# A change to a kernel

A Trainium2 kernel in raw Bass. Each change is traced through the code before it is run; then its result is given, and at the end why.

## The inputs

From the reference program:

~~~python
D_MODEL = 1024
BATCH = 1
SEQ = 256
DEPTH = 2
N_EVEN = (DEPTH + 1) // 2
N_ODD = DEPTH // 2
A_WIDTH = D_MODEL // 2
A_HEADS = 4
A_HEAD_DIM = A_WIDTH // A_HEADS
MLSTM_CHUNK = 128
CONV_WIDTH = 5
B_WIDTH = D_MODEL - A_WIDTH
B_GROUPS = 4
B_GROUP_DIM = B_WIDTH // B_GROUPS
SGU_CHUNK = 128
AB_IN = 4 * A_WIDTH + 4 * A_HEADS + 2 * B_WIDTH
C_HEADS = 16
C_NOPE = 64
C_ROPE = 32
C_V = 64
Q_LORA = 384
KV_LORA = 256
C_IN = Q_LORA + KV_LORA + C_ROPE
ROPE_BASE = 10000.0
Q_BLOCK = 128
D_FF = 4 * D_MODEL
EPS = 1e-6
DEPTH_2 = 1
N_HEADS = 16
HEAD_DIM = D_MODEL // N_HEADS
N_MIXERS = 2
CHUNK = 64
LEFT_CHUNKS = 8
BAND = (LEFT_CHUNKS + 1) * CHUNK
REL_CLIP = 128
N_REL = (CHUNK - 1) + REL_CLIP + 1
D_FF_2 = int(math.ceil(D_MODEL * 8 / 3 / 256) * 256)
N_A_LAYERS = (DEPTH_2 + N_MIXERS - 1) // N_MIXERS
RMS_EPS = 1e-6
_drawn_inputs = setup_inputs
def setup_inputs(seed=0):
    out = dict(first_inputs(seed))
    for name, value in second_inputs(seed + 1).items():
        if name != "x":
            out[name + "_2"] = value
    return out
def setup_inputs(seed=0):
    import zlib
    import numpy as np
    out = dict(_drawn_inputs(seed))
    spreads = {}
    factors = {'ab_norm': 2.903,
     'ab_head_g': 7.141,
     'ab_v_g': 7.022,
     'ab_bs': 7.614,
     'c_norm': 8.0,
     'c_q_g': 8.0,
     'c_kv_g': 8.0,
     'g_pre_mix_2': 3.263,
     'g_post_mix_2': 3.514,
     'g_pre_ffn_2': 3.67,
     'g_post_ffn_2': 4.847}
    for name, (base, spread) in spreads.items():
        noise = np.random.default_rng([zlib.crc32(name.encode()), seed]).standard_normal(out[name].shape)
        drawn = base * np.exp(spread * noise) if base else spread * noise
        out[name] = __import__('jax').numpy.asarray(drawn.astype(out[name].dtype))
    for name, factor in factors.items():
        out[name] = (out[name] * factor).astype(out[name].dtype)
    return out
~~~

## The kernel

This version passes the check below. Parts that the changes do not touch are left out, as marked.

~~~python
import math
from contextlib import ExitStack
import concourse.bass as bass
import numpy as np
from concourse import mybir
F32 = mybir.dt.float32
F32R = mybir.dt.float32r
I32 = mybir.dt.int32
ALU = mybir.AluOpType
ACT = mybir.ActivationFunctionType
AX = mybir.AxisListType
P = 128
D = 1024
KB = D // P
S = 256
TB = S // P
PIECE = 2048
RING = 3
EPS = 1e-6
NEG = -1.0e30
A_W, A_H, A_D, TAPS = 512, 4, 128, 5
PAD = (TAPS - 1) // 2
B_W, B_G = 512, 4
C_H, C_NOPE, C_ROPE, C_V = 16, 64, 32, 64
C_QK = C_NOPE + C_ROPE
# ... lines 26 to 28 left out
CH = 256
D_FF = 4096
FC = D_FF // CH
H2, HD2, CHUNK = 16, 64, 64
# ... lines 33 to 37 left out
P_QK, P_VA, P_VB, P_U, P_OA, P_AOUT = 0, 4, 6, 8, 10, 12
# ... lines 39 to 41 left out
P_UKV = P_UQ + 3
P_COUT = P_UKV + 2
P_FFN1 = P_COUT + 4
P_V2 = P_FFN1 + 2 * FC
P_QK2 = P_V2 + 4
P_O2 = P_QK2 + 8
P_GLU = P_O2 + 4
PIECES = P_GLU + 3 * GC
# ... lines 50 to 55 stand in the diff
VECS = 69 + TAPS * KB
JOBS = {}
for _name, _n, _w in [("ab0", 1, D), ("ab1", 1, D), ("vb", 8, 128), ("ha", 8, 128), ("ffn00", 1, D), ("ffn01", 1, D),
                      ("c0", 1, D), ("c1", 1, D), ("cq0", 1, Q_LORA), ("ckv0", 1, KV_LORA),
# ... lines 60 to 62 left out
    JOBS[_name] = (sum(v[1] for v in JOBS.values()), _n, _w)
JOB_AT = {name: i for i, name in enumerate(JOBS)}
SS_ACT = ["ab0", "ab1", "ffn00", "ffn01", "c0", "c1", "cq0", "ckv0", "cq1", "ckv1", "ffn10", "ffn11", "fin0", "fin1",
          "pre0", "pre1", "pm0", "pm1", "glu0", "glu1", "pf0", "pf1"]
# ... lines 67 to 73 stand in the diff
PI_2 = float(np.float32(round((TWO_PI - PI_1) * 2 ** 20) / 2 ** 20))
PI_3 = TWO_PI - PI_1 - PI_2
ROUND = 1.5 * 2.0 ** 23
PI_IN = 3.1415925
def build(nc, d, out):
    ctx = ExitStack()
    with ctx:
        def sb(name, shape, dt=F32):
            return ctx.enter_context(nc.sbuf_tensor(name, shape, dt))
        def sem(name):
            return ctx.enter_context(nc.semaphore(name))
        psum = ctx.enter_context(nc.psum_tensor("psum", [P, 8, 512], F32))
# ... lines 86 to 89 left out
        xn = sb("xn", [P, TB, D])
        h_hi = sb("h_hi", [P, KB, S], F32R)
        h_lo = sb("h_lo", [P, KB, S], F32R)
# ... lines 93 to 95 left out
        g_hi = sb("g_hi", [P, 3, 2 * S], F32R)
        g_lo = sb("g_lo", [P, 3, 2 * S], F32R)
# ... lines 98 to 109 left out
        n_stat = sum(v[1] for v in JOBS.values())
# ... lines 111 to 120 left out
        rel_t = sb("rel_t", [H2, N_REL])
# ... lines 122 to 174 left out
        qfT = cc(C_H, S)
        v_tok = cc(TB, D)
        prob = cc(2, 2 * S)
        probT = cc(2, 2 * S)
# ... lines 179 to 181 left out
        nmax = cc(2, C_H)
        psm = cc(2, C_H)
        pinv = cc(2, C_H)
# ... lines 185 to 189 left out
        v2 = c2(TB, D)
        s2 = c2(2, 3 * P)
        prob2 = c2(2, 3 * P)
        probT2 = c2(2, 3 * P)
        nmax2 = c2(2, H2)
        psm2 = c2(2, H2)
        pinv2 = c2(2, H2)
# ... lines 197 to 232 left out
        xn_ready = sem("xn_ready")
        turned = sem("turned")
        h_hi_ready = sem("h_hi_ready")
        h_lo_ready = sem("h_lo_ready")
# ... lines 237 to 283 left out
        evac_vc1 = sem("evac_vc1")
        evac_q = sem("evac_q")
# ... lines 286 to 293 stand in the diff
        w_in = d["ab_w_in"][0].rearrange("(k p) n -> p k n", p=P)
        w_uv0 = 4 * A_W + 4 * A_H
        def rows_of(w, k0, k1):
            return w.rearrange("(k p) n -> p k n", p=P)[:, k0:k1, :]
        def cols_of(w, k0, k1, c0, c1):
            return w.rearrange("(k p) n -> p k n", p=P)[:, k0:k1, c0:c1]
# ... lines 300 to 303 left out
        for first, c0 in ((P_VA, 1024), (P_OA, 1536), (P_U, w_uv0), (P_VB, w_uv0 + B_W)):
            for j in range(2):
                SRC[first + j] = cols_of(ab_w, 4 * j, 4 * j + 4, c0, c0 + 512)
        for first, w in ((P_AOUT, d["ab_w_out"][0]), (P_COUT, d["c_w_out"][0]), (P_O2, d["w_o_2"][0])):
            for j in range(4):
                rows = PAIRS[T_AMIX][j] if first == P_AOUT else j
                SRC[first + j] = rows_of(w, 2 * rows, 2 * rows + 2)
        for j, (k0, k1) in enumerate(((0, 3), (3, 6), (6, 8))):
            SRC[P_CIN + j] = rows_of(c_w, k0, k1)
# ... lines 313 to 316 left out
        for j in range(8):
            c0 = (j % 2) * D + (j // 2) * CH
            SRC[P_QK2 + j] = cols_of(qkv, 0, KB, c0, c0 + CH)
# ... lines 320 to 326 left out
        def part(t, n, a):
            w = width(n)
            return t[:, n % RING, 0:w].rearrange("p (a b) -> p a b", a=a)
        def views(n, t, is_raw):
# ... lines 331 to 335 left out
            else:
                w = w.rearrange("p (k v h e) -> p v k h e", k=2, h=8, v=2)
# ... lines 338 to 343 stand in the diff
            c = VEC[name] + i
            return cols[:, c:c + 1]
        def gain(t, k):
            if t == T_AB:
                return col("ab_norm", k)
            if t == T_AMIX:
# ... lines 350 to 354 left out
            if t == T_LAT:
# ... lines 356 to 376 left out
        def _(sp):
# ... lines 378 to 434 left out
            for tb in range(TB):
                for half in range(2):
                    cs = slice(half * 512, (half + 1) * 512)
# ... lines 438 to 441 left out
        def _(pool):
            steps = [0]
            def step(ins):
                steps[0] += 1
                ins.then_inc(pool_step, 1)
                pool.wait_ge(pool_step, steps[0])
# ... lines 448 to 453 left out
            def rms(name):
                c0, n, w = JOBS[name]
# ... lines 456 to 459 left out
                step(pool.tensor_scalar(msq[:, c0:c0 + n], ssq[:, c0:c0 + n], 1.0 / w, EPS, ALU.mult, ALU.add))
                power = mone[:, :] if name in SQUARED else mhalf[:, 0:n]
                pool.tensor_tensor(rstd[:, c0:c0 + n], msq[:, c0:c0 + n], power, ALU.pow)\
# ... lines 463 to 476 left out
            pool.dma_start(rel_dram.ap(), rel_ext[:, :].unsqueeze(1).to_broadcast([H2, P, EXT])).then_inc(rel_stored, 16)
            for name in ("ffn00", "ffn01", "c0", "c1", "cq0", "ckv0", "cq1", "ckv1"):
                rms(name)
            pool.wait_ge(krT_ready, 1)
            pool.tensor_copy(kfT[C_NOPE:C_QK, 0:C_H, :],
# ... lines 482 to 488 stand in the diff
                    pool.dma_start(fin_row, d["final_norm"].partition_broadcast(P)).then_inc(rows2_loaded, 16)
                    pool.dma_start(pm_row, d["g_post_mix_2"][0].partition_broadcast(P)).then_inc(rows2_loaded, 16)
# ... lines 491 to 497 left out
        def _(act):
            steps = [0]
            def step(ins):
                steps[0] += 1
                ins.then_inc(act_step, 1)
                act.wait_ge(act_step, steps[0])
            def hi(n):
                if n >= PIECES:
                    return
                act.wait_ge(arrived[n % RING], 16 * (n // RING + 1))
                if n >= RING:
                    act.wait_ge(piece_used, n - RING + 1)
                for dst, src in zip(views(n, w_hi, False), views(n, raw, True)):
                    ins = act.activation(dst, src, ACT.Copy)
                ins.then_inc(hi_ready, 1)
            def hi_loop(n0, i):
                slot = n0 % RING
                act.wait_ge(arrived[slot], 16 * (n0 // RING + 1) + 32 * i)
                act.wait_ge(piece_used, n0 - RING + 1 + 6 * i)
                act.activation(w_hi[:, slot, :], raw[:, slot, :], ACT.Copy).then_inc(hi_ready, 1)
# ... lines 518 to 529 stand in the diff
                    act.wait_ge(ss_act, sums[0])
                sums[0] += 1
                act.activation(junk[:, 0:src.shape[-1]], src, ACT.Square, scale=scale,
# ... lines 533 to 537 left out
            def row_out(n, b):
                act.wait_ge(row_spread, n + 1)
                act.activation(r_row[:, :], bank(b)[:, 0:S], ACT.Copy).then_inc(row_ready, 1)
# ... lines 541 to 546 left out
            act.activation(cols[:, 0:KB], bank(0)[:, 0:KB], ACT.Copy).then_inc(cols_ready, 1)
            act.wait_ge(cols_ready, 1)
            turn(T_AB)
            act.wait_ge(arrived[0], 16)
            for c in range(2):
                cs = slice(c * PIECE // 2, (c + 1) * PIECE // 2)
                act.activation(w_hi[:, 0, cs], raw[:, 0, cs], ACT.Copy).then_inc((hi_half, hi_ready)[c], 1)
            act.wait_ge(gw_loaded, 16)
            act.activation(gw_hi[:, :, :], gw_raw[:, :, :], ACT.Copy).then_inc(gw_hi_ready, 1)
# ... lines 556 to 558 left out
            hi(1)
            hi(2)
            act.wait_ge(vecs_turned, 2)
            act.activation(wsT[:, :, :], bank(1).rearrange("p (g t) -> p g t", g=B_G), ACT.Copy)
            act.activation(cols[:, KB:], bank(3)[:, KB:VECS], ACT.Copy).then_inc(cols_ready, 1)
# ... lines 564 to 572 left out
            for j in range(4):
                hi(P_QK + j + RING)
            act.wait_ge(rstd_ready, JOB_AT["ab1"] + 1)
            hi(P_VA + RING)
# ... lines 577 to 585 left out
            act.activation(a_col[:, :, :], tc[:, 0], ACT.Copy).then_inc(gcols_ready, 1)
# ... lines 587 to 597 left out
            def decay_of(u):
# ... lines 599 to 604 left out
                at = back * A_H + h
# ... lines 606 to 633 left out
            def ffn(first, hb, t, jobs, x_at):
# ... lines 635 to 637 left out
                def hidden(c, r, n_w1):
# ... lines 639 to 643 left out
                    act.activation(g_hi[:, r, :], g_act[:, r, :], ACT.Square).then_inc(g_hi_ready, 1)
                hidden(0, 0, first)
                hi(first + RING)
                def chunk(c, j, i):
                    n = first + 1 + 2 * j
                    hidden(c + 1, (j + 1) % 3, n + 6 * i)
                    if isinstance(i, int):
                        hi(n + 6 * i + RING)
                        hi(n + 6 * i + 1 + RING)
# ... lines 653 to 661 left out
            turn(T_C)
            hi(P_CIN + RING - 1)
            squares_x(("c0", "c1"), X_AT["c"])
            act.wait_ge(rstd_ready, JOB_AT["c1"] + 1)
            for j in range(2):
                hi(P_CIN + j + RING)
            for tb in range(TB):
# ... lines 669 to 672 left out
                for name, c0, w in (("cq", 0, Q_LORA), ("ckv", Q_LORA, KV_LORA)):
                    squares(bank(2 * tb, 2)[:, c0:c0 + w], JOBS[f"{name}{tb}"][0], rs(f"c{tb}"))
            turn(T_LAT)
            hi(P_CIN + 2 + RING)
            for j in range(3):
                act.wait_ge(piece_used, P_UQ + j + 1)
                for tb in range(TB):
                    ins = act.activation(q_tok[:, tb, j * 512:(j + 1) * 512], bank(2 * j + tb), ACT.Copy,
                                         scale=float(C_QK) ** -0.5)
                ins.then_inc(evac_q, 1)
                if j == 0:
                    act.wait_ge(krr_turned, 1)
                    act.activation(krT[C_NOPE:C_QK, :], psum[C_NOPE:C_QK, 7, 0:S], ACT.Copy).then_inc(krT_ready, 1)
                hi(P_UQ + j + RING)
            for j in range(2):
                act.wait_ge(piece_used, P_UKV + j + 1)
                act.activation(kfT[0:C_NOPE, 8 * j:8 * j + 8:2, :],
                               bank((6, 2)[j], 2)[0:C_NOPE, :].rearrange("p (h t) -> p h t", h=4), ACT.Copy)\
                    .then_inc(evac_k, 1)
            act.wait_ge(evac_q, 3)
            for half in range(TB):
                ins = act.activation(v_tok[:, half, 512:], bank(4 + half), ACT.Copy)
            ins.then_inc(evac_vc1, 1)
            for n in range(1, 8, 2):
                act.wait_ge(qf_turned, n + 1)
                act.activation(qfT[0:C_QK, 2 * n:2 * n + 2, :],
# ... lines 699 to 714 stand in the diff
            hi(P_V2 + RING - 1)
            squares_x(("fin0", "fin1"), X_AT["fin"])
            hi(P_V2 + RING)
            squares_x(("pre0", "pre1"), X_AT["pre"])
            row_out(1, 5)
            for n in range(2):
                act.wait_ge(piece_used, P_V2 + 2 * n + 2)
                act.wait_ge(r_both_ready, 1)
                for tb in range(TB):
                    act.activation(v2[:, tb, n * 512:(n + 1) * 512], bank(2 * n + tb), ACT.Copy,
                                   scale=r_both[:, tb:tb + 1]).then_inc(evac_v2, 1)
                hi(P_V2 + 2 * n + 1 + RING)
                if n == 0:
                    hi(P_V2 + 2 + RING)
            def copy_pt(h):
                act.wait_ge(at_pt[1], h + 1)
                if h >= 2:
                    act.wait_ge(at_pv[1], h - 1)
                act.activation(probT2[:, h % 2, :], bank(4 + h % 2)[:, 0:3 * P], ACT.Copy).then_inc(at_ptsb[1], 1)
            def exp2(h):
                act.wait_ge(at_max[1], h + 1)
                if h >= 2:
                    act.wait_ge(at_pt[1], h - 1)
                for qb, (c0, c1) in enumerate(((0, P), (P, 3 * P))):
                    ins = act.activation(prob2[:, h % 2, c0:c1], s2[:, h % 2, c0:c1], ACT.Exp, scale=-1.0,
# ... lines 740 to 758 stand in the diff
                for tb in range(TB):
                    if tb == 0:
                        act.wait_ge(acc_half, stage + 1)
# ... lines 762 to 765 left out
            turn(T_GLU)
            hi(P_GLU + RING - 1)
# ... lines 768 to 773 left out
            def glu_hi(c, r):
                act.wait_ge(mul_out, hb + c + 1)
                act.activation(g_hi[:, r, :], g_mul[:, r, :], ACT.Copy).then_inc(g_hi_ready, 1)
            silu_glu(0, 0)
            hi(first + RING)
            glu_hi(0, 0)
            hi(first + 1 + RING)
            def glu_chunk(c, j, i):
                n = first + 2 + 3 * j
                silu_glu(c + 1, (j + 1) % 2)
                ahead = hi if isinstance(i, int) else hi_loop
# ... lines 785 to 799 left out
        def _(dve):
            steps = [0]
            def step(ins):
                steps[0] += 1
                ins.then_inc(dve_step, 1)
                dve.wait_ge(dve_step, steps[0])
            def lo(n):
                if n >= PIECES:
                    return
                dve.wait_ge(hi_ready, n + 1)
                for dst, src, high in zip(views(n, w_lo, False), views(n, raw, True), views(n, w_hi, False)):
                    ins = dve.tensor_tensor(dst, src, high, ALU.subtract)
                ins.then_inc(lo_ready, 1)
# ... lines 813 to 817 left out
            def turn(t, *part_of):
                part_of = part_of or (None,)
                for at, q in list(enumerate(PAIRS[t]))[slice(*part_of)]:
                    dve.wait_ge(h_hi_ready, t_base(t) + at + 1)
                    for k in range(2 * q, min(2 * q + 2, T_BLOCKS[t])):
                        g = gain(t, k)
                        ins = dve.scalar_tensor_tensor(
                            out=h_lo[:, k, :], in0=bank(4 + q)[:, (k % 2) * S:(k % 2 + 1) * S],
                            scalar=1.0 if g is None else g, in1=h_hi[:, k, :], op0=ALU.mult, op1=ALU.subtract)
                    ins.then_inc(h_lo_ready, 1)
# ... lines 828 to 832 left out
            def acc_wait(stage, last, tb):
                if tb == 0:
                    dve.wait_ge(acc_half, stage + 1)
                else:
                    dve.wait_ge(piece_used, last + 1)
            def residual(stage, last, jobs=None):
                for tb in range(TB):
                    if jobs:
                        rs_wait(jobs[tb])
                    acc_wait(stage, last, tb)
# ... lines 843 to 862 left out
            dve.tensor_tensor(gw_lo[:, :, :], gw_raw[:, :, :], gw_hi[:, :, :], ALU.subtract).then_inc(gw_ready, 1)
# ... lines 864 to 888 left out
            def qk_out(j):
                dve.wait_ge(piece_used, P_QK + j + 1)
                b0 = 2 * QK_ORDER[j]
                dve.tensor_tensor(qk_pad[:, b0:b0 + 2, PAD:PAD + S],
                                  bank(QK_ORDER[j]).rearrange("p (b t) -> p b t", b=2),
                                  r_row[:, :].unsqueeze(1).to_broadcast([P, 2, S]), ALU.mult).then_inc(evac_qk, 1)
# ... lines 895 to 918 left out
            rows = bank(6, 2)[0:A_H, :].rearrange("p (d q t) -> p d q t", d=2, q=2)
# ... lines 920 to 944 left out
            c0 = JOBS["vb"][0]
            dve.tensor_reduce(ssq[:, c0:c0 + 8], sq_g, AX.X, ALU.add).then_inc(ss_dve, 1)
# ... lines 947 to 957 left out
            def unit_out(u):
# ... lines 959 to 961 left out
                at = back * A_H + h
# ... lines 963 to 1008 left out
            dve.tensor_reduce(ssq[:, c1:c1 + 8], sq_g, AX.X, ALU.add).then_inc(ss_dve, 1)
# ... lines 1010 to 1013 left out
            for tb in range(TB):
                dve.tensor_tensor(xn[:, tb, 0:A_W], hsum[:, tb, :], oa[:, tb, :], ALU.mult).then_inc(xn_ready, 1)
# ... lines 1016 to 1023 left out
            dve.tensor_copy(rel_ext[:, n1:EXT], rel_t[:, 0:1].to_broadcast([H2, EXT - n1])).then_inc(rel_built, 1)
# ... lines 1025 to 1042 left out
            def ffn(first, hb, t, jobs, stage):
                turn(t)
                lo(first + RING - 1)
                def hidden(c, r):
# ... lines 1047 to 1050 left out
                    dve.tensor_tensor(g_lo[:, r, :], g_mul[:, r, :], g_hi[:, r, :], ALU.subtract)\
                        .then_inc(g_lo_ready, 1)
                hidden(0, 0)
                lo(first + RING)
                def chunk(c, j, i):
                    n = first + 1 + 2 * j
                    hidden(c + 1, (j + 1) % 3)
                    if isinstance(i, int):
                        lo(n + 6 * i + RING)
                        lo(n + 6 * i + 1 + RING)
# ... lines 1061 to 1068 left out
                residual(stage, first + 2 * FC - 1, jobs)
            ffn(P_FFN0, 0, T_FFN0, ("ffn00", "ffn01"), 1)
            dve.memset(krr[:, :, 0:C_NOPE], 0.0).then_inc(krr_zero, 1)
            turn(T_C)
            for j in range(-1, 2):
                lo(P_CIN + j + RING)
            def rope(first, second, out_lo, out_hi, cos, sin, t):
# ... lines 1076 to 1079 left out
                dve.tensor_tensor(out_lo, t[0], t[1], ALU.subtract)
                return dve.tensor_tensor(out_hi, t[2], t[3], ALU.add)
            kr = psum[:, :, :].rearrange("p (t b) c -> p t (b c)", b=2)[:, 0:TB, Q_LORA + KV_LORA:C_IN]
            for tb in range(TB):
                rs_wait(f"ckv{tb}")
                for name, c0, w in (("cq", 0, Q_LORA), ("ckv", Q_LORA, KV_LORA)):
                    ins = dve.tensor_scalar(xn[:, tb, c0:c0 + w], bank(2 * tb, 2)[:, c0:c0 + w], rs(f"c{tb}"),
                                            rs(f"{name}{tb}"), ALU.mult, ALU.mult)
                ins.then_inc(xn_ready, 1)
# ... lines 1089 to 1091 left out
            rope(krs[:, :, 0:HALF], krs[:, :, HALF:], krr[:, :, C_NOPE:C_NOPE + HALF], krr[:, :, C_NOPE + HALF:],
                 trig[:, 0], trig[:, 1], rk).then_inc(krr_ready, 1)
            turn(T_LAT)
# ... lines 1095 to 1101 stand in the diff
            for tb in range(TB):
                rope(qv[:, tb, :, C_NOPE:C_NOPE + HALF], qv[:, tb, :, C_NOPE + HALF:],
                     qv[:, tb, :, C_NOPE:C_NOPE + HALF], qv[:, tb, :, C_NOPE + HALF:],
                     cs[0][:, tb], cs[1][:, tb], [t[:, tb] for t in rp]).then_inc(q_roped, 1)
            for j in range(2):
                if j == 0:
                    dve.wait_ge(piece_used, P_UKV + j + 1)
                    for half in range(TB):
                        ins = dve.tensor_copy(v_tok[:, half, j * 512:(j + 1) * 512], bank((0, 4)[j] + half))
# ... lines 1111 to 1114 left out
                if j == 0:
                    lo(P_UQ + 2 + RING)
            for n in range(0, 8, 2):
                dve.wait_ge(qf_turned, n + 1)
# ... lines 1119 to 1153 stand in the diff
            turn(T_2)
            lo(P_V2 + RING - 1)
            dve.wait_ge(rows2_loaded, 48)
            for tb in range(TB):
                rs_wait(f"fin{tb}")
                for half in range(2):
                    cs = slice(half * 512, (half + 1) * 512)
# ... lines 1161 to 1163 left out
            c0, c1 = JOBS["fin0"][0], JOBS["pre0"][0]
            dve.tensor_tensor(r_both[:, :], rstd[:, c0:c0 + TB], rstd[:, c1:c1 + TB], ALU.mult)\
# ... lines 1166 to 1168 left out
            for j in range(4):
                lo(P_V2 + j + RING)
            dve.wait_ge(bias_ready, 1)
            dve.wait_ge(row_ready, 2)
            def bias_max(h):
                dve.wait_ge(at_s[1], h + 1)
                if h >= 2:
                    dve.wait_ge(at_exp[1], h - 1)
                for qb, (c0, c1, k0) in enumerate(((0, P, P), (P, 3 * P, 0))):
                    ins = dve.tensor_tensor_reduce(s2[:, h % 2, c0:c1], bank(2 + h % 2)[:, c0:c1],
# ... lines 1179 to 1187 stand in the diff
                                         scalar=1.0 if j % 2 else float(HD2) ** -0.5,
                                         in1=r_row[:, :].unsqueeze(1).to_broadcast([P, 2, S]),
# ... lines 1190 to 1203 stand in the diff
                for tb in range(TB):
# ... lines 1205 to 1211 stand in the diff
                        dve.scalar_tensor_tensor(out=x[:, tb, cs], in0=xn[:, tb, cs], scalar=rs(jobs[tb]),
                                                 in1=x[:, tb, cs], op0=ALU.mult, op1=ALU.add).then_inc(x_ready, 1)
            post_norm(("pm0", "pm1"), (1.0, 1.0), pm_row)
            turn(T_GLU)
            lo(P_GLU + RING - 1)
# ... lines 1217 to 1219 left out
            def glu_scale(c, r, n_gate):
                dve.wait_ge(piece_used, n_gate + 1)
                dve.tensor_tensor(g_act[:, r, :].rearrange("p (f t) -> p f t", f=2),
                                  bank(4 + 2 * r).rearrange("p (f t) -> p f t", f=2),
                                  r_row[:, :].unsqueeze(1).to_broadcast([P, 2, S]), ALU.mult).then_inc(gate_scaled, 1)
# ... lines 1225 to 1228 left out
            def glu_lo(c, r):
                dve.wait_ge(g_hi_ready, hb + c + 1)
                dve.tensor_tensor(g_lo[:, r, :], g_mul[:, r, :], g_hi[:, r, :], ALU.subtract).then_inc(g_lo_ready, 1)
            dve.wait_ge(row_ready, 3)
            glu_scale(0, 0, first)
            lo(first + RING)
            glu_mul(0, 0, first + 1)
            glu_lo(0, 0)
            lo(first + 1 + RING)
            def glu_chunk(c, j, i):
                n = first + 2 + 3 * j
                r = (j + 1) % 2
                ahead = lo if isinstance(i, int) else lo_loop
# ... lines 1242 to 1258 left out
        def _(pe):
            def product(dst, stat, mov, first, last):
# ... lines 1261 to 1269 stand in the diff
            def turn(t, x_at=None, parts=None):
                n = T_BLOCKS[t]
                if x_at is not None:
                    parts = [(tb, 4 * g, 4 * g + 4, 2 * tb + g + 1) for tb in range(TB) for g in range(2)]
                elif parts is None:
                    parts = [(tb, 0, n, tb + 1) for tb in range(TB)]
                for tb, k0, k1, count in parts:
                    if t == T_AB:
                        pe.wait_ge(x_loaded[tb], 16)
                    elif x_at is not None:
                        pe.wait_ge(x_ready, x_at + count)
                    elif count is None:
                        pe.wait_ge(sgu_read, 2)
                    else:
                        pe.wait_ge(xn_ready, XN_AT[t] + count)
                    for k in range(k0, k1):
                        at = (k % 2) * S + tb * P
                        ins = pe.transpose(bank(4 + k // 2)[:, at:at + P],
# ... lines 1288 to 1294 stand in the diff
                wh = w_hi[:, slot, :].rearrange("p (k c) -> p k c", k=KB)
                wl = w_lo[:, slot, :].rearrange("p (k c) -> p k c", k=KB)
                f = i // 2
                for k in range((i % 2) * KB // 2, (i % 2 + 1) * KB // 2):
                    if first_use and f == 0 and k % 2 == 0:
                        h_wait(t, k)
                    ins = product(bank(b)[:, f * S:(f + 1) * S],
                                  (wh[:, k, f * P:(f + 1) * P], wl[:, k, f * P:(f + 1) * P]),
                                  h_block(k), k == 0, k == KB - 1)
# ... lines 1304 to 1308 left out
            def moving_slice(first, j, banks, i, t=None):
                if i == 0:
                    split(first + j)
                wh, wl = part(w_hi, first + j, 4), part(w_lo, first + j, 4)
# ... lines 1313 to 1315 left out
                for k in (2 * (i % 2), 2 * (i % 2) + 1):
                    ins = product(bank(banks[tb]), h_block(4 * j + k, tb), (wh[:, k, :], wl[:, k, :]),
# ... lines 1318 to 1320 left out
            def moving(first, banks, t=None):
                for j in range(2):
                    for i in range(4):
                        moving_slice(first, j, banks, i, t)
            def out_piece(act_of, n_slot, first, last, between=None):
                wh = w_hi[:, n_slot, :].rearrange("p (k c) -> p k c", k=2)
                wl = w_lo[:, n_slot, :].rearrange("p (k c) -> p k c", k=2)
                for tb in range(TB):
                    for k in range(2):
                        for h in range(2):
                            ins = product(bank(2 * tb + h), act_of(k, tb),
                                          (wh[:, k, h * 512:(h + 1) * 512], wl[:, k, h * 512:(h + 1) * 512]),
                                          first and k == 0, last and k == 1)
                    if last and tb == 0:
                        ins.then_inc(acc_half, 1)
                    if between and tb == 0:
                        between()
                ins.then_inc(piece_used, 1)
            def out_product(first, t, js=range(4), between=None):
                for j in js:
# ... lines 1341 to 1347 stand in the diff
                for tb in range(TB):
                    ins = pe.matmul(bank(b)[:, tb * P:(tb + 1) * P], ones[:, :], diag[:, tb, :], start=True, stop=True)
# ... lines 1350 to 1353 left out
            turn(T_AB, 0)
# ... lines 1355 to 1362 left out
            for tb in range(TB):
                for k in range(KB):
                    ins = product(bank(7)[:, 16 * tb:16 * tb + 16], h_block(k, tb), (gw_hi[:, k, :], gw_lo[:, k, :]),
# ... lines 1366 to 1380 left out
            for dq in range(4):
                for tb in range(TB):
                    at = dq * S + tb * P
                    src = gates[:, 2 * tb + dq // 2, (dq % 2) * A_H:(dq % 2 + 1) * A_H]
                    ins = pe.transpose(bank(6, 2)[0:A_H, at:at + P], src, ident[:, :])
# ... lines 1386 to 1390 left out
            for q, rows in enumerate((a_row, mt_row)):
                for tb in range(TB):
                    for back in range(2):
                        at = 16 * q + 8 * tb + A_H * back
# ... lines 1395 to 1524 left out
            for j in range(3):
# ... lines 1526 to 1528 left out
                for tb in range(TB):
                    for k in range(3):
                        if j == 0 and tb == 0:
                            h_wait(T_LAT, k)
                        ins = product(bank(2 * j + tb), h_block(k, tb), (wh[:, k, :], wl[:, k, :]), k == 0, k == 2)
                ins.then_inc(piece_used, 1)
                if j == 0:
                    pe.wait_ge(krr_ready, 1)
                    pe.wait_ge(krr_zero, 1)
                    for tb in range(TB):
                        ins = pe.transpose(psum[0:C_QK, 7, tb * P:(tb + 1) * P], krr[:, tb, :], ident[:, :])
                    ins.then_inc(krr_turned, 1)
            h_wait(T_LAT, 4)
            pe.wait_ge(krT_ready, 1)
            for j in range(2):
                n = P_UKV + j
                split(n)
                wh, wl = part(w_hi, n, 2), part(w_lo, n, 2)
                pe.wait_ge(evac_q, j + 1)
                for pair in range(4):
                    hs = slice(pair * P, (pair + 1) * P)
                    for k in range(2):
                        product(bank((6, 2)[j], 2)[:, pair * S:(pair + 1) * S],
                                (wh[:, k, hs], wl[:, k, hs]), h_block(3 + k), k == 0, k == 1)
                if j == 1:
                    pe.wait_ge(evac_q, 3)
                for tb in range(TB):
                    for k in range(2):
                        ins = product(bank((0, 4)[j] + tb), h_block(3 + k, tb), (wh[:, k, 512:], wl[:, k, 512:]),
# ... lines 1558 to 1562 left out
            for n in range(8):
# ... lines 1564 to 1568 left out
                for i in range(2):
                    h = 2 * n + i
                    for tb in range(TB):
                        at = i * S + tb * P
                        ins = pe.transpose(bank((6, 7, 0, 1)[n % 4])[0:C_QK, at:at + P],
                                           q_tok[:, tb, h * C_QK:(h + 1) * C_QK], ident[:, :])
# ... lines 1575 to 1577 left out
            pe.wait_ge(evac_vc1, 1)
            pe.wait_ge(kfT_rope, 1)
            def c_scores(h):
# ... lines 1581 to 1614 stand in the diff
            moving(P_V2, (0, 1), T_2)
            moving_slice(P_V2 + 2, 0, (2, 3), 0)
# ... lines 1617 to 1621 left out
            def scores2(h):
                if h % 4 == 0:
                    pe.wait_ge(evac_qk2, h // 2 + 2)
                if h == 0:
                    pe.wait_ge(evac_v2, 4)
                if h >= 2:
                    pe.wait_ge(at_max[1], h - 1)
                rows = slice(HD2 * (h % 2), HD2 * (h % 2 + 1))
                for qb, (c0, c1) in enumerate(((0, P), (P, 3 * P))):
                    ins = pe.matmul(bank(2 + h % 2)[:, c0:c1], qT2[rows, h // 2, qb * P:(qb + 1) * P],
# ... lines 1632 to 1638 stand in the diff
                    ins = pe.transpose(bank(4 + h % 2)[:, b * P:(b + 1) * P], prob2[:, h % 2, b * P:(b + 1) * P],
                                       ident[:, :])
# ... lines 1641 to 1660 stand in the diff
                    pe.wait_ge(evac_qk2, j - 1)
                for i in range(4):
# ... lines 1663 to 1671 stand in the diff
            def gate_up(c, r, n0, i):
                split(n0 + 6 * i)
# ... lines 1674 to 1686 left out
            def glu_down(c, r, n0, i, start, stop):
                split(n0 + 6 * i)
                pe.wait_ge(g_lo_ready, hb + c + 1)
                out_piece(lambda k, tb: (g_hi[:, r, k * S + tb * P:k * S + (tb + 1) * P],
                                         g_lo[:, r, k * S + tb * P:k * S + (tb + 1) * P]), n0 % RING, start, stop)
# ... lines 1692 to 1721 left out
~~~

## The check

Each version is built for the chip and then run in the instruction-level simulator with its race detector on. The run must end, and the outputs must be finite and agree with the reference within bounds. A version can fail by a data race, a semaphore race, a deadlock, NaN or inf, wrong values, a read of memory that it has not written, or a refusal by the build. The simulator fills memory that was never written with NaN and refuses most reads of bytes that still belong to an earlier tile.

## Change 1, to the kernel above

~~~diff
--- before.py
+++ after.py
@@ -50,6 +50,7 @@
 QK_ORDER = (0, 2, 1, 3)
 T_AB, T_AMIX, T_FFN0, T_C, T_LAT, T_CMIX, T_FFN1, T_2, T_2MIX, T_GLU = range(10)
 T_BANKS = [4, 4, 4, 4, 3, 4, 4, 4, 4, 4]
+DIRECT = (T_CMIX, T_2MIX)
 T_BLOCKS = [8, 8, 8, 8, 5, 8, 8, 8, 8, 8]
 VEC = {"ab_norm": 0, "ab_head_g": 8, "ab_bs": 12, "c_norm": 16, "c_q_g": 24, "c_kv_g": 27,
        "ffn_norm": 29, "g_pre_mix_2": 45, "g_pre_ffn_2": 53, "final_norm": 61, "ab_conv": 69}
@@ -67,7 +68,7 @@
 SQUARED = ("ffn00", "ffn01", "ffn10", "ffn11")
 SS_DVE = ["vb", "ha"]
 X_AT = {"ffn0": 0, "c": 4, "ffn1": 8, "fin": 12, "pre": 16, "glu": 20, "out": 24}
-XN_AT = {T_AMIX: 0, T_LAT: 2, T_CMIX: 4, T_2MIX: 8}
+XN_AT = {T_AMIX: 0, T_LAT: 2}
 PAIRS = {t: (2, 3, 0, 1) if t == T_AMIX else tuple(range(T_BANKS[t])) for t in range(len(T_BANKS))}
 TWO_PI = 2 * math.pi
 PI_1 = 6.28125
@@ -286,8 +287,9 @@
         q_roped = sem("q_roped")
         qf_turned = sem("qf_turned")
         qf_ready = sem("qf_ready")
-        at_s, at_max, at_exp, at_pt, at_ptsb, at_pv = [
-            [sem(f"{n}{i}") for i in range(2)] for n in ("scores", "maxed", "exped", "pturned", "pcopied", "pv")]
+        at_s, at_max, at_exp, at_norm, at_pt, at_ptsb, at_pv = [
+            [sem(f"{n}{i}") for i in range(2)]
+            for n in ("scores", "maxed", "exped", "normed", "pturned", "pcopied", "pv")]
         evac_qk2 = sem("evac_qk2")
         evac_v2 = sem("evac_v2")
         bias_ready = sem("bias_ready")
@@ -338,6 +340,12 @@
             return [w[:, 0], w[:, 1]]
         def t_base(t):
             return sum(T_BANKS[:t])
+        def turned_base(t):
+            return sum(T_BANKS[s] for s in range(t) if s not in DIRECT)
+        def mix_part(t, q, h, g):
+            if t == T_2MIX and q < 3:
+                return g[:, q, :]
+            return h[:, 2 * q:2 * q + 2, :].rearrange("p k s -> p (k s)")
         def bank(b, n=1):
             return psum[:, b:b + n, :].rearrange("p b c -> p (b c)")
         def col(name, i):
@@ -482,7 +490,7 @@
                              krT[C_NOPE:C_QK, :].unsqueeze(1).to_broadcast([C_ROPE, C_H, S])).then_inc(kfT_rope, 1)
             for name in ("ffn10", "ffn11", "fin0", "fin1", "pre0", "pre1"):
                 if name == "ffn10":
-                    pool.wait_ge(turned, t_base(T_CMIX) + T_BANKS[T_CMIX])
+                    pool.wait_ge(at_pv[0], C_H)
                     pool.wait_ge(rel_stored, 16)
                     pool.dma_start(bias2[:, :, :], bass.AP(rel_dram, P - 1, [[EXT - 1, P], [P * EXT, H2], [1, S]]))\
                         .then_inc(bias_loaded, 16)
@@ -518,12 +526,15 @@
             def turn(t, *part_of):
                 part_of = part_of or (None,)
                 for at, q in list(enumerate(PAIRS[t]))[slice(*part_of)]:
-                    act.wait_ge(turned, t_base(t) + at + 1)
+                    act.wait_ge(turned, turned_base(t) + at + 1)
                     for k in range(2 * q, min(2 * q + 2, T_BLOCKS[t])):
                         g = gain(t, k)
                         ins = act.activation(h_hi[:, k, :], bank(4 + q)[:, (k % 2) * S:(k % 2 + 1) * S], ACT.Copy,
                                              scale=1.0 if g is None else g)
                     ins.then_inc(h_hi_ready, 1)
+            def mix_hi(t, q, pv, b):
+                act.wait_ge(pv, 4 * q + 4)
+                act.activation(mix_part(t, q, h_hi, g_hi), bank(b), ACT.Copy).then_inc(h_hi_ready, 1)
             sums = [0]
             def squares(src, c, scale=1.0):
                 if sums[0]:
@@ -699,16 +710,30 @@
                                bank((6, 7, 0, 1)[n % 4])[0:C_QK, :].rearrange("p (h t) -> p h t", h=2), ACT.Copy)\
                     .then_inc(qf_ready, 1)
             act.activation(exp_warm[:, :], mone[:, :], ACT.Exp)
-            for h in range(C_H):
+            def exp_c(h):
                 act.wait_ge(at_max[0], h + 1)
                 if h >= 2:
                     act.wait_ge(at_pt[0], h - 1)
                 for qb in range(2):
-                    ins = act.activation(prob[:, h % 2, qb * S:(qb + 1) * S], bank(4 + h % 2)[:, qb * S:(qb + 1) * S],
+                    ins = act.activation(prob[:, h % 2, qb * S:(qb + 1) * S], bank(h % 2)[:, qb * S:(qb + 1) * S],
                                          ACT.Exp, bias=nmax[:, qb, h:h + 1], accum_out=psm[:, qb, h:h + 1])
                 ins.then_inc(at_exp[0], 1)
-            turn(T_CMIX)
-            for j in range(-2, 3):
+            def copy_pc(h):
+                act.wait_ge(at_pt[0], h + 1)
+                if h >= 2:
+                    act.wait_ge(at_pv[0], h - 1)
+                act.activation(probT[:, h % 2, :], bank(2 + h % 2), ACT.Copy).then_inc(at_ptsb[0], 1)
+            for i in range(C_H + 2):
+                if i < C_H:
+                    exp_c(i)
+                if i >= 2:
+                    copy_pc(i - 2)
+                if i == 3:
+                    hi(P_COUT + 1)
+                if i % 4 == 3 and i >= 7:
+                    mix_hi(T_CMIX, (i - 7) // 4, at_pv[0], 4 + (i - 7) // 4)
+            mix_hi(T_CMIX, 3, at_pv[0], 7)
+            for j in range(-1, 3):
                 hi(P_COUT + j + RING)
             ffn(P_FFN1, FC, T_FFN1, ("ffn10", "ffn11"), X_AT["ffn1"])
             turn(T_2)
@@ -740,19 +765,22 @@
                                          bias=nmax2[:, qb, h:h + 1], accum_out=psm2[:, qb, h:h + 1])
                 ins.then_inc(at_exp[1], 1)
             for j in range(8):
-                if j >= 2:
-                    exp2(2 * j - 4)
-                    if j > 2:
-                        copy_pt(2 * j - 5)
-                    exp2(2 * j - 3)
-                    copy_pt(2 * j - 4)
+                for h in (2 * j - 4, 2 * j - 3):
+                    if h >= 0:
+                        exp2(h)
+                    if h >= 2:
+                        copy_pt(h - 2)
+                if j in (5, 7):
+                    mix_hi(T_2MIX, (j - 5) // 2, at_pv[1], (j - 5) // 2)
                 if j < 7:
                     hi(P_QK2 + j + RING)
-            for h in range(12, H2):
-                exp2(h)
-                copy_pt(h - 1)
-            copy_pt(H2 - 1)
-            turn(T_2MIX)
+            for h in range(12, H2 + 2):
+                if h < H2:
+                    exp2(h)
+                copy_pt(h - 2)
+                if h == 15:
+                    mix_hi(T_2MIX, 2, at_pv[1], 0)
+            mix_hi(T_2MIX, 3, at_pv[1], 1)
             for j in range(-1, 3):
                 hi(P_O2 + j + RING)
             def squares_acc(stage, last, jobs, pre):
@@ -1095,7 +1123,7 @@
             lo(P_CIN + 2 + RING)
             for j in range(2):
                 lo(P_UQ + j + RING)
-            dve.wait_ge(turned, t_base(T_LAT) + 3)
+            dve.wait_ge(turned, turned_base(T_LAT) + 3)
             qv = q_tok[:, :, :].rearrange("p t (h e) -> p t h e", h=C_H)
             cs = [trig[:, i].unsqueeze(2).to_broadcast([P, TB, C_H, HALF]) for i in range(2)]
             dve.wait_ge(evac_q, 3)
@@ -1119,35 +1147,32 @@
                 dve.tensor_copy(qfT[0:C_QK, 2 * n:2 * n + 2, :],
                                 bank((6, 7, 0, 1)[n % 4])[0:C_QK, :].rearrange("p (h t) -> p h t", h=2))\
                     .then_inc(evac_k2, 1)
-            def pt_out(h):
-                dve.wait_ge(at_pt[0], h + 1)
-                if h >= 2:
-                    dve.wait_ge(at_pv[0], h - 1)
-                dve.tensor_copy(probT[:, h % 2, :], bank(6 + h % 2)).then_inc(at_ptsb[0], 1)
+            def mix_lo(t, q, b):
+                dve.wait_ge(h_hi_ready, t_base(t) + q + 1)
+                dve.tensor_tensor(mix_part(t, q, h_lo, g_lo), bank(b), mix_part(t, q, h_hi, g_hi), ALU.subtract)\
+                    .then_inc(h_lo_ready, 1)
             def head_max(h):
                 dve.wait_ge(at_s[0], h + 1)
-                dve.tensor_reduce(nmax[:, :, h], bank(4 + h % 2).rearrange("p (q k) -> p q k", q=2), AX.X, ALU.max,
+                dve.tensor_reduce(nmax[:, :, h], bank(h % 2).rearrange("p (q k) -> p q k", q=2), AX.X, ALU.max,
                                   negate=True).then_inc(at_max[0], 1)
-            def mixed(g, banks, hd, sums, inv, exped, pv):
-                hs = slice(8 * g, 8 * g + 8)
-                dve.wait_ge(exped, 8 * g + 8)
-                step(dve.reciprocal(inv[:, :, hs], sums[:, :, hs]))
-                dve.wait_ge(pv, 8 * g + 8)
-                for qb in range(TB):
-                    dve.tensor_tensor(xn[:, qb, g * 512:(g + 1) * 512].rearrange("p (h e) -> p h e", h=8),
-                                      bank(banks[qb]).rearrange("p (h e) -> p h e", h=8),
-                                      inv[:, qb, hs].unsqueeze(2).to_broadcast([P, 8, hd]), ALU.mult)\
-                        .then_inc(xn_ready, 1)
-            for h in range(C_H + 1):
-                if h < C_H:
-                    head_max(h)
-                if h >= 1:
-                    pt_out(h - 1)
-                if h == 10:
-                    mixed(0, (0, 2), C_V, psm, pinv, at_exp[0], at_pv[0])
-            mixed(1, (1, 3), C_V, psm, pinv, at_exp[0], at_pv[0])
-            turn(T_CMIX)
-            for j in range(-2, 3):
+            def normalise(h, layer, sums, inv, parts):
+                dve.wait_ge(at_exp[layer], h + 1)
+                step(dve.reciprocal(inv[:, :, h:h + 1], sums[:, :, h:h + 1]))
+                for qb, part in enumerate(parts):
+                    ins = dve.tensor_scalar(part, part, inv[:, qb, h:h + 1], None, ALU.mult)
+                ins.then_inc(at_norm[layer], 1)
+            for i in range(C_H + 1):
+                if i < C_H:
+                    head_max(i)
+                if i >= 1:
+                    h = i - 1
+                    normalise(h, 0, psm, pinv, [prob[:, h % 2, qb * S:(qb + 1) * S] for qb in range(2)])
+                if i == 3:
+                    lo(P_COUT + 1)
+                if i % 4 == 3 and i >= 7:
+                    mix_lo(T_CMIX, (i - 7) // 4, 4 + (i - 7) // 4)
+            mix_lo(T_CMIX, 3, 7)
+            for j in range(-1, 3):
                 lo(P_COUT + j + RING)
             residual(2, P_COUT + 3)
             ffn(P_FFN1, FC, T_FFN1, ("ffn10", "ffn11"), 3)
@@ -1179,9 +1204,13 @@
                                                    bias2[:, h, k0:S], -1.0, -NEG, ALU.add, ALU.min,
                                                    nmax2[:, qb, h:h + 1])
                 ins.then_inc(at_max[1], 1)
+            def normalise2(h):
+                normalise(h, 1, psm2, pinv2, [prob2[:, h % 2, 0:P], prob2[:, h % 2, P:3 * P]])
             for j in range(8):
                 if j >= 2:
                     bias_max(2 * j - 4)
+                    if j > 2:
+                        normalise2(2 * j - 5)
                 dve.wait_ge(piece_used, P_QK2 + j + 1)
                 dst = (kT2 if j % 2 else qT2)[:, 2 * (j // 2):2 * (j // 2) + 2, :]
                 dve.scalar_tensor_tensor(out=dst, in0=bank(6 + j % 2).rearrange("p (b t) -> p b t", b=2),
@@ -1190,14 +1219,17 @@
                                          op0=ALU.mult, op1=ALU.mult).then_inc(evac_qk2, 1)
                 if j >= 2:
                     bias_max(2 * j - 3)
-                if 2 * j - 3 == 9:
-                    mixed(0, (0, 1), HD2, psm2, pinv2, at_exp[1], at_pv[1])
+                    normalise2(2 * j - 4)
+                if j in (5, 7):
+                    mix_lo(T_2MIX, (j - 5) // 2, (j - 5) // 2)
                 if j < 7:
                     lo(P_QK2 + j + RING)
-            for h in range(12, H2):
-                bias_max(h)
-            mixed(1, (0, 1), HD2, psm2, pinv2, at_exp[1], at_pv[1])
-            turn(T_2MIX)
+            for h in range(12, H2 + 1):
+                if h < H2:
+                    bias_max(h)
+                normalise2(h - 1)
+            mix_lo(T_2MIX, 2, 0)
+            mix_lo(T_2MIX, 3, 1)
             for j in range(-1, 3):
                 lo(P_O2 + j + RING)
             def post_norm(jobs, pre, row):
@@ -1205,7 +1237,6 @@
                     dve.wait_ge(ss_act, SS_ACT.index(jobs[tb]) + 1)
                     step(dve.scalar_tensor_tensor(out=xn[:, tb, :], in0=bank(2 * tb, 2), scalar=pre[tb],
                                                   in1=row, op0=ALU.mult, op1=ALU.mult))
-                for tb in range(TB):
                     rs_wait(jobs[tb])
                     for half in range(2):
                         cs = slice(half * 512, (half + 1) * 512)
@@ -1261,9 +1292,12 @@
                 pe.matmul(dst, stat[0], mov[0], start=first, stop=False)
                 pe.matmul(dst, stat[0], mov[1], start=False, stop=False)
                 return pe.matmul(dst, stat[1], mov[0], start=False, stop=last)
-            def h_block(k, tb=None):
+            def h_block(k, tb=None, t=None):
                 if tb is None:
                     return h_hi[:, k, :], h_lo[:, k, :]
+                if t == T_2MIX:
+                    at = (k % 2) * S + tb * P
+                    return [mix_part(t, k // 2, a, b)[:, at:at + P] for a, b in ((h_hi, g_hi), (h_lo, g_lo))]
                 return h_hi[:, k, tb * P:(tb + 1) * P], h_lo[:, k, tb * P:(tb + 1) * P]
             def split(n):
                 pe.wait_ge(lo_ready, n + 1)
@@ -1288,7 +1322,6 @@
                                            (x if x_at is not None else xn)[:, tb, k * P:(k + 1) * P], ident[:, :])
                         if tb == TB - 1 and (k % 2 or k == n - 1):
                             ins.then_inc(turned, 1)
-            by_groups = [(tb, 4 * g, 4 * g + 4, 2 * g + tb + 1) for g in range(2) for tb in range(TB)]
             def h_wait(t, k):
                 pe.wait_ge(h_lo_ready, t_base(t) + PAIRS[t].index(k // 2) + 1)
             def stationary_slice(slot, t, b, i, first_use=False):
@@ -1341,7 +1374,7 @@
                     k0 = 2 * PAIRS[t][j]
                     split(first + j)
                     h_wait(t, k0)
-                    out_piece(lambda k, tb: h_block(k0 + k, tb), (first + j) % RING, j == 0, j == 3,
+                    out_piece(lambda k, tb: h_block(k0 + k, tb, t), (first + j) % RING, j == 0, j == 3,
                               between if j == js[-1] else None)
             def spread_row(n, b):
                 pe.wait_ge(diag_ready, 2 * n + 2)
@@ -1581,34 +1614,32 @@
                 if h >= 2:
                     pe.wait_ge(at_exp[0], h - 1)
                 for qb in range(2):
-                    ins = pe.matmul(bank(4 + h % 2)[:, qb * S:(qb + 1) * S], qfT[0:C_QK, h, qb * P:(qb + 1) * P],
+                    ins = pe.matmul(bank(h % 2)[:, qb * S:(qb + 1) * S], qfT[0:C_QK, h, qb * P:(qb + 1) * P],
                                     kfT[0:C_QK, h, :], start=True, stop=True)
                 ins.then_inc(at_s[0], 1)
             def c_turn(h):
-                pe.wait_ge(at_exp[0], h + 1)
+                pe.wait_ge(at_norm[0], h + 1)
                 if h >= 2:
                     pe.wait_ge(at_ptsb[0], h - 1)
                 for kb in range(2):
                     for qb in range(2):
                         at = kb * S + qb * P
-                        ins = pe.transpose(bank(6 + h % 2)[:, at:at + P],
+                        ins = pe.transpose(bank(2 + h % 2)[:, at:at + P],
                                            prob[:, h % 2, qb * S + kb * P:qb * S + (kb + 1) * P], ident[:, :])
                 ins.then_inc(at_pt[0], 1)
             def c_pv(h):
                 pe.wait_ge(at_ptsb[0], h + 1)
-                for qb in range(2):
-                    for kb in range(2):
-                        ins = pe.matmul(bank(2 * qb, 2)[:, h * C_V:(h + 1) * C_V],
-                                        probT[:, h % 2, kb * S + qb * P:kb * S + (qb + 1) * P],
-                                        v_tok[:, kb, h * C_V:(h + 1) * C_V], start=kb == 0, stop=kb == 1)
+                rows, c0 = slice(C_V * (h % 2), C_V * (h % 2 + 1)), (h // 2 % 2) * S
+                for kb in range(2):
+                    ins = pe.matmul(psum[rows, 4 + h // 4, c0:c0 + S], v_tok[:, kb, h * C_V:(h + 1) * C_V],
+                                    probT[:, h % 2, kb * S:(kb + 1) * S], start=kb == 0, stop=kb == 1)
                 ins.then_inc(at_pv[0], 1)
             def pipeline(n, *stages):
                 for i in range(n + len(stages) - 1):
                     for lag, stage in enumerate(stages):
-                        if 0 <= i - lag < n:
+                        if stage and 0 <= i - lag < n:
                             stage(i - lag)
-            pipeline(C_H, c_scores, c_turn, c_pv)
-            turn(T_CMIX, parts=by_groups)
+            pipeline(C_H, c_scores, None, c_turn, c_pv)
             out_product(P_COUT, T_CMIX)
             ffn(P_FFN1, FC, T_FFN1, X_AT["ffn1"])
             turn(T_2, X_AT["fin"])
@@ -1632,7 +1663,7 @@
                                     kT2[rows, h // 2, 0:c1 - c0], start=True, stop=True)
                 ins.then_inc(at_s[1], 1)
             def turn2(h):
-                pe.wait_ge(at_exp[1], h + 1)
+                pe.wait_ge(at_norm[1], h + 1)
                 if h >= 2:
                     pe.wait_ge(at_ptsb[1], h - 1)
                 for b in range(3):
@@ -1641,20 +1672,20 @@
                 ins.then_inc(at_pt[1], 1)
             def pv2(h):
                 pe.wait_ge(at_ptsb[1], h + 1)
-                if h == 8:
-                    pe.wait_ge(xn_ready, XN_AT[T_2MIX] + 2)
-                for qb, blocks in enumerate((((0, 0),), ((1, 0), (2, 1)))):
-                    for b, kb in blocks:
-                        ins = pe.matmul(bank(qb)[:, (h % 8) * HD2:(h % 8 + 1) * HD2], probT2[:, h % 2, b * P:(b + 1) * P],
-                                        v2[:, kb, h * HD2:(h + 1) * HD2], start=kb == 0, stop=kb == qb)
-                ins.then_inc(at_pv[1], 1)
+                if h >= 8 and h % 4 == 0:
+                    pe.wait_ge(h_lo_ready, t_base(T_2MIX) + h // 4 - 1)
+                rows, c0 = slice(HD2 * (h % 2), HD2 * (h % 2 + 1)), (h // 2 % 2) * S
+                out_h = psum[rows, h // 4 % 2, c0:c0 + S]
+                pe.matmul(out_h, v2[:, 0, h * HD2:(h + 1) * HD2], probT2[:, h % 2, 0:S], start=True, stop=False)
+                pe.matmul(out_h[:, P:S], v2[:, 1, h * HD2:(h + 1) * HD2], probT2[:, h % 2, S:3 * P],
+                          start=False, stop=True).then_inc(at_pv[1], 1)
             def step2(i):
                 if i < H2:
                     scores2(i)
-                if 0 <= i - 1 < H2:
-                    turn2(i - 1)
                 if 0 <= i - 2 < H2:
-                    pv2(i - 2)
+                    turn2(i - 2)
+                if 0 <= i - 3 < H2:
+                    pv2(i - 3)
             for j in range(8):
                 split(P_QK2 + j)
                 if j >= 2:
@@ -1663,9 +1694,8 @@
                     stationary_slice((P_QK2 + j) % RING, T_2, 6 + j % 2, i)
                     if j >= 2 and i % 2:
                         step2(2 * (j - 2) + i // 2)
-            for i in range(12, H2 + 2):
+            for i in range(12, H2 + 3):
                 step2(i)
-            turn(T_2MIX, parts=by_groups)
             out_product(P_O2, T_2MIX)
             turn(T_GLU, X_AT["glu"])
             hb, first = 2 * FC, P_GLU
~~~

### Trace

1. Hunks in order.
- `DIRECT` added; `XN_AT` loses T_CMIX and T_2MIX; semaphore pair `at_norm` added.
- `turned_base` skips DIRECT phases. `mix_part` picks g[:, q] for T_2MIX with q<3, else h blocks 2q, 2q+1.
- Pool's bias2 load now waits `at_pv[0]` ≥ 16.
- ACT: `turn` uses `turned_base`; `mix_hi` is new; layer C scores move to banks 0/1; `copy_pc` copies banks 2/3 to probT; layer 2 copies lag by two, with mix_hi at j=5, j=7, h=15 and the end.
- DVE: `mix_lo` and `normalise` replace `mixed` and `pt_out`; both final `turn` calls go; `post_norm` merges its two loops.
- PE: `h_block` takes t; `by_groups` is gone; layer C uses banks 0/1, 2/3 and pv banks 4..7; `pv2` uses banks 0/1 with a new wait; both mix turns are removed.

2. Semaphore bases. No `turned` increment remains for T_CMIX or T_2MIX, and `turned_base` leaves out exactly those. mix_hi and mix_lo each increment once per q, four per phase, so `t_base` still counts `h_hi_ready` and `h_lo_ready`. These agree.

3. Layout. Head h of layer C goes to rows 64·(h%2), bank 4+h//4, columns (h//2%2)·256. Head 5 gives rows 64..127, bank 5, columns 0..255, which is feature block k=2, part q=1. `mix_part` for q=1 is blocks 2 and 3. The output starts at partition 0 or 64, both 32-aligned column tiles as the Trainium skill's TensorE page asks.

4. Accumulation in `pv2`. The first matmul (start=True) writes 256 columns from key block 0. The second adds probT2[:, h%2, 256:384] (q1 with k1) to columns 128..255. The previous start set those bits, so it adds. Another head's start clears bits of finished groups only. No matmul with stop=True writes the first half, but the Trainium skill's PSUM page says last_mm has no observable effect on hardware. The values are right.

5. Layer C pipeline. PE trip i runs scores(i), turn(i-2), pv(i-3), for i = 0..18. At i=3, turn(1) wants at_norm ≥ 2, given by normalise(1) on DVE trip 2 after head_max(2), whose scores are from PE trip 2. pv(0) wants copy_pc(0), on ACT trip 2 after exp_c(2), which wants turn(0) of PE trip 2. At i=10, pv(7) wants copy_pc(7), ACT trip 9, whose exp_c(9) wants turn(7), PE trip 9. At i=18, pv(15) wants copy_pc(15), ACT trip 17. mix_hi at trip 7 wants pv(3), PE trip 6. There is no cycle.

6. Layer C buffers. exp_c(h) overwrites prob[h%2] after at_pt ≥ h-1, so after turn(h-2), itself after normalise(h-2). Scores(h) rewrites bank h%2 after exp(h-2), and turn(h) rewrites bank 2+h%2 after copy_pc(h-2). Bank 4 is complete at pv(3), and pv(4) moves to bank 5; DVE reads it after `h_hi_ready`, so ACT and DVE do not overlap there. Whether banks 0/1 are free of the q transposes at scores(0) depends on waits in lines 1575 to 1577, left out.

7. Output product of layer C. `out_piece` writes `bank(2 * tb + h)`, banks 0..3. The mix parts sit in banks 4..7. Reads of banks 0..3 by exp(15) and copy_pc(15) precede pv(15). It is safe even though `h_wait` covers just one part at a time.

8. Pool. bias2 is loaded after pv(15). All readers of prob, probT, v_tok and qfT precede that increment, so reuse of that space holds on the printed lines. hi(P_COUT+1) moved to trip 3 wants piece P_UKV used, already past; lo follows it.

9. Layer 2 order. PE j=7 runs step2(10) and step2(11). pv2(8) waits `t_base(T_2MIX) + 1`, given by DVE mix_lo(q=0) at j=5, which wants ACT mix_hi after pv(3), PE trip 6, also j=5. pv2(12) waits +2, given at DVE j=7 from pv(7), PE trip 10. Tail: ACT h=15 mix_hi(q=2) wants pv(11), PE trip 14; pv2(15), trip 18, wants copy_pt(15), ACT h=17. There is no deadlock. The reuse of bank 0 for heads 8..11 and bank 1 for 12..15 is covered.

10. SBUF parts in layer 2. g_hi/g_lo were last read by FFN1 on PE, long before pv(3). h blocks 6 and 7 are rewritten after pv(15), past all QK2 products. Both are covered.

11. Is the end of layer 2 like step 7? After `for i in range(12, H2 + 3): step2(i)`, PE goes straight to `out_product(P_O2, T_2MIX)`. Trip j=0 has k0=0, `split(P_O2)`, then `h_wait(t, 0)`.
- split wants lo(P_O2). `lo(P_QK2 + j + RING)` at j=5 is P_QK2+8 = P_O2, so it was done long before.
- h_wait wants `t_base + 0 + 1`, which pv2(8) already required.
Neither holds PE. The first product then writes bank(0), start=True, and the next bank(1).

12. Who still reads those banks? `mix_lo(T_2MIX, 2, 0)` reads bank 0 on DVE after the loop's normalise2(15). `mix_hi(T_2MIX, 3, at_pv[1], 1)` reads bank 1 on ACT only once at_pv[1] = 16, and `mix_lo(T_2MIX, 3, 1)` reads it later still. Waits for +3 and +4 come only at pieces j=2 and j=3 of out_product, after pieces 0 and 1 have written banks 0..3. `out_piece` has no wait of its own. Step2's last waits, `at_ptsb[1]` ≥ 16 and at_norm ≥ 16, come before mix_lo(2) on DVE and mix_hi(3) on ACT. So nothing orders the PE write of bank 1 against the ACT and DVE reads of heads 12..15, nor bank 0 against mix_lo(2).

13. The removed `turn(T_2MIX, parts=by_groups)` carried waits for `xn_ready` up to +4, after DVE had read banks 0/1; that ordering went with it.

14. `post_norm` merged: tb=0 updates x before the tb=1 accumulator is scaled. PE's next writes are T_GLU transposes in banks 4..7, while DVE reads banks 2/3. The per-tb waits remain.

15. Weighing. The unordered access in steps 11 and 12 exists on every schedule, because ACT's read of bank 1 starts only after pv(15), just when PE moves on to overwrite it. Wrong values would follow, but the race detector meets the conflict first. The forecast is a data race on PSUM banks 0 and 1 between the w_o_2 product and the last mix parts.

Verdict before the run: it fails with a data race (chance of passing: 4 in 100).

### Result

The version failed with a data race.

~~~text
PsumBankConflict: PSUM bank conflict (core 0): PE WRITE(psum) and the earlier DVE READ(psum) both use PSUM bank 0, partitions 0-31, and nothing orders them: the earlier instruction is DVE instruction #621 and engine PE is only synchronized with DVE instructions through #620.
Prior Instruction I-2542 : DVE TensorTensor wait:S[h_hi_ready]>=34 out=[dt.float32r@g_lo_set+1024:[[1536, 128], [1, 512]]] in=[dt.float32@psum_set:[[4096, 128], [1, 512]], dt.float32r@g_hi_set+1024:[[1536, 128], [1, 512]]] op=AluOpType.subtract  update:S[h_lo_ready]++1
Current Instruction I-5938 :  PE Matmult wait:S[h_lo_ready]>=32 out=[dt.float32@psum_set:[[4096, 128], [1, 512]]] in=[dt.float32r@w_hi_set+4096:[[6144, 128], [1, 512]], dt.float32r@g_hi_set:[[1536, 128], [1, 128]]] start_tensor_calc=True stop_tensor_calc=False tile_size=(128, 128) tile_position=(0, 0) 
~~~

## Trying a fix

Steps 11 and 12 found it. DVE #621, waiting `h_hi_ready` >= 34 = 31+2+1, is `mix_lo(T_2MIX, 2, 0)`; the PE write to bank 0 waits only `h_lo_ready` >= 32, part 0. A repair must hold the first product until all four parts have left banks 0 and 1.

~~~diff
--- before.py
+++ after.py
@@ -1697,4 +1697,5 @@
             for i in range(12, H2 + 3):
                 step2(i)
+            pe.wait_ge(h_lo_ready, t_base(T_2MIX) + T_BANKS[T_2MIX])
             out_product(P_O2, T_2MIX)
             turn(T_GLU, X_AT["glu"])
~~~

The count 35 arrives after `mix_lo(T_2MIX, 3, 1)`, which follows `mix_lo(T_2MIX, 2, 0)` on DVE and both ACT copies through `h_hi_ready`, so banks 0 and 1 are free. Banks 2 and 3 were released through `at_norm`. No cycle arises: the last `pv2` precedes the wait. What remains is a fault the first one hid, in the product's operands or the merged `post_norm`; its printed waits look sound. Chance of passing: 88 in 100.

The patched version passed the check.

The run confirms that the wait closes the reported conflict on bank 0 and that no second fault shows; the patched version was not run on a chip. It cures the fault and keeps the change. "must hold the first product" is too strong: the first write to bank 0 needs only +3, that to bank 1 +4. Separate waits just before those two writes, which both lie inside the first `out_piece` call, would also do.

## Why change 1 failed

Accesses of two engines to one PSUM bank and quadrant have to be ordered; here a product's first write to a bank has to come after another engine's last read of what the bank held. The rule comes from the message and the Trainium skill's PSUM page, by which hardware does not arbitrate. A chip can be harmed: the product may also overwrite values still to be read. Before the change `mixed` raised `xn_ready` after its read of each bank, and the mix turn waited for both.

The trace in hindsight. Steps 11 and 12 decided it, with "`out_piece` has no wait of its own", and they hold. Step 13 names the lost protection correctly. Step 6 left the freedom of banks 0 and 1 at `scores(0)` in layer C to lines left out; the patched version keeps that code and passes, so the check finds nothing there. The reported pair is bank 0; the bank 1 conflict of step 12 follows from the code but was not reached.

To carry over. When a change removes a step, such as the transposes here, list the semaphore waits that went with it, and check that the next product's first write to each bank is ordered after the last read of what that bank held, not just after its own first operand.
